# A change to a kernel

A Trainium2 kernel in Tile. Each change is traced through the code before it is run; then its result is given, and at the end why.

## The inputs

From the reference program:

~~~python
D_MODEL = 1024
BATCH = 1
SEQ = 256
DEPTH = 2
EPS = 1e-6
ROPE_THETA = 500000.0
Q_BLOCK = 128
D_FF = 2816
NEG_BIG = -1e30
FORCE_SCORE = 1e9
A_HEADS = 6
A_Q_RANK = 192
A_KV_RANK = 128
A_NOPE = 64
A_ROPE = 32
A_V = 64
B_HEADS = 6
B_KV_GROUPS = 2
B_HPG = B_HEADS // B_KV_GROUPS
B_DH = 64
B_ROT = B_DH // 4
CMP_LEN = 32
CMP_STRIDE = 16
SLC_LEN = 64
SLC_TOPN = 16
WINDOW = 512
C_HEADS = 4
C_DH = 32
C_ROT = C_DH // 4
MIX_WIDTH = A_HEADS * A_V + B_HEADS * B_DH + C_HEADS * 2 * C_DH
A_COLS = A_Q_RANK + A_KV_RANK + A_ROPE
B_COLS = B_HEADS * B_DH + 6 * B_KV_GROUPS * B_DH + 3 * B_HEADS
C_COLS = 3 * C_HEADS * 2 * C_DH
IN_COLS = A_COLS + B_COLS + C_COLS
DEPTH_2 = 1
D_MIX = 2 * D_MODEL
D_SSD = D_MIX // 2
D_SC = D_MIX - D_SSD
SSD_HEADDIM = 64
SSD_HEADS = D_SSD // SSD_HEADDIM
SSD_GROUPS = 4
SSD_HPG = SSD_HEADS // SSD_GROUPS
SSD_STATE = 128
SSD_CONV = 4
D_XBC = D_SSD + 2 * SSD_GROUPS * SSD_STATE
CHUNK = 128
SC_GROUPS = 16
SC_CONV = 3
N_META = 16
TOP_K = 2
def setup_inputs(seed=0):
    out = dict(first_inputs(seed))
    for name, value in second_inputs(seed + 1).items():
        if name != "x":
            out[name + "_2"] = value
    return out
def setup_inputs(seed=0):
    import zlib
    import numpy as np
    out = dict(_drawn_inputs(seed))
    spreads = {}
    factors = {'mla_q_norm': 6.252,
     'mla_kv_norm': 6.299,
     'nsa_pe_k': 5.56,
     'diff_sub_norm': 3.485,
     'ssd_conv_b_2': 2.965,
     'ssd_norm_2': 3.706,
     'sc_norm_2': 3.328,
     'norm_ffn_2': 3.145,
     'router_group_b_2': 4.363,
     'router_expert_b_2': 4.185,
     'norm_final_2': 2.833}
    for name, (base, spread) in spreads.items():
        noise = np.random.default_rng([zlib.crc32(name.encode()), seed]).standard_normal(out[name].shape)
        drawn = base * np.exp(spread * noise) if base else spread * noise
        out[name] = jnp.asarray(drawn.astype(out[name].dtype))
    for name, factor in factors.items():
        out[name] = (out[name] * factor).astype(out[name].dtype)
    return out
~~~

## The kernel

This version passes the check below. Parts that the changes do not touch are left out, as marked.

~~~python
import math
from contextlib import ExitStack, contextmanager
from itertools import zip_longest
import numpy as np
import concourse.bass as bass
import concourse.tile as tile
from concourse import mybir
from concourse.masks import make_identity
F32 = mybir.dt.float32
F32R = mybir.dt.float32r
BF = mybir.dt.bfloat16
I32 = mybir.dt.int32
AF = mybir.ActivationFunctionType
OP = mybir.AluOpType
X = mybir.AxisListType.X
T = 256
NM = 16
TM = T + NM
D = 1024
KD = 8
DFF = 2816
EPS = 1e-6
NEG = -1e30
class Block:
    def __init__(self, tc, a, out, ctx):
        self.tc, self.nc, self.a, self.out, self.ctx = tc, tc.nc, a, out, ctx
        ent = ctx.enter_context
        self.cp = ent(tc.tile_pool(name="consts", bufs=1))
        self.sp = ent(tc.tile_pool(name="small", bufs=1))
        self.wp = ent(tc.tile_pool(name="weights", bufs=1))
        ent(tc.nc.allow_non_contiguous_dma(reason="small vectors and column slices"))
    @contextmanager
    def phase(self, name, **banks):
        before = getattr(self, "ap", None)
        with ExitStack() as ctx:
            self.ap = self.pool(ctx, name)
            if banks:
                self.psum(ctx, name, **banks)
            yield
        self.ap = before
    def pool(self, ctx, name, **kw):
        return ctx.enter_context(self.tc.tile_pool(name=name, bufs=1, reuse_waits="tile", **kw))
    def psum(self, ctx, name, **banks):
        self.ps = self.pool(ctx, name + "_psum", space=bass.MemoryType.PSUM)
        self.banks = banks
    def dense_pools(self, ctx):
        self.xp = self.pool(ctx, "operands", side="right")
        self.wsp = self.pool(ctx, "split", side="right")
        self.rp = self.pool(ctx, "residual", side="right")
    def big(self, name, dt=F32, n=T):
        t = self.xp.tile([128, KD * TM], dt, name=name, tag="x", bufs=4)
        return t[:, :KD * n].rearrange("p (k n) -> p k n", n=n)
    def mm(self, out, lhsT, rhs, start=True, stop=True):
        return self.nc.tensor.matmul(out, lhsT, rhs, start=start, stop=stop, skip_group_check=True)
    def mm3(self, out, wh, wl, xh, xl, start, stop):
        self.mm(out, wh, xh, start, False)
        self.mm(out, wh, xl, False, False)
        self.mm(out, wl, xh, False, stop)
    def bank(self, tag, name):
        return self.ps.tile([128, 512], F32, name=name, tag=tag, bufs=self.banks[tag])
    def rsqrt(self, dst, v, n, p=128, eng=None, tag="nw"):
        nc = self.nc
        e = eng or nc.gpsimd
        seed = self.sp.tile([128, n], I32, name="seed", tag=f"{tag}i{n}", bufs=2)
        t = self.sp.tile([128, n], F32, name="nwt", tag=f"{tag}t{n}", bufs=2)
        y = self.sp.tile([128, n], F32, name="nwy", tag=f"{tag}y{n}", bufs=2)
# ... lines 67 to 69 left out
        for i in range(3):
            o = dst if i == 2 else y
            e.tensor_tensor(t, y, y, op=OP.mult)
            if e is nc.vector:
# ... lines 74 to 79 left out
    def load(self, segs, k, n, name="st"):
        st = self.wp.tile([128, 2048], F32, name=name, tag="st", bufs=4)
        v = st[:, :k * n].rearrange("p (k n) -> p k n", n=n)
        for c, src in segs:
            self.nc.sync.dma_start(v[:, :, c:c + src.shape[2]], src)
        return st, k, n
    def split(self, unit, by):
        st, k, n = unit
        sv = st[:, :k * n].rearrange("p (k n) -> p k n", n=n)
        out = []
        for i in range(2):
            kk, nn = (k, n // 2) if by == "n" else (k // 2, n)
            src = sv[:, :, i * nn:(i + 1) * nn] if by == "n" else sv[:, i * kk:(i + 1) * kk]
            hl = []
            for name in ("wh", "wl"):
                w = self.wsp.tile([128, 1024], F32R, name=name, tag=name, bufs=5)
                hl.append(w[:, :kk * nn].rearrange("p (k n) -> p k n", n=nn))
            self.nc.scalar.activation(hl[0], src, AF.Copy)
            self.nc.vector.tensor_sub(hl[1], src, hl[0].bitcast(F32))
            out.append(hl)
        return out
    def cols(self, w, *segs):
        wv = w.rearrange("(k p) c -> p k c", p=128)
        out, c = [], 0
        for a, b in segs:
            out.append((c, wv[:, :, a:b]))
            c += b - a
        return self.load(out, wv.shape[1], c)
    def rows(self, w, r0, k):
        return self.load([(0, w[r0:r0 + k * 128, :].rearrange("(k p) c -> p k c", p=128))], k, w.shape[1])
    def setup(self):
# ... lines 111 to 114 left out
        self.ident = cp.tile([128, 128], F32, name="ident")
        make_identity(nc, self.ident)
        self.identb = cp.tile([128, 128], BF, name="identb")
        nc.vector.tensor_copy(self.identb, self.ident)
        self.ones = cp.tile([128, 128], F32, name="ones")
# ... lines 120 to 122 left out
        self.xT = self.rp.tile([128, KD, T], F32, name="xT")
# ... lines 124 to 131 left out
    def vecs(self, name, rows_, eng=None):
# ... lines 133 to 137 left out
        o, at = 0, {}
# ... lines 139 to 145 left out
        v = self.cp.tile([128, 128], F32, name=name)
# ... lines 147 to 164 left out
    def operand(self, g, x, c0, c1, xh, xl):
        nc = self.nc
        for j in range(c0, c1):
            nc.scalar.activation(xh[:, j], x[:, j], AF.Copy, scale=g[:, j:j + 1])
            nc.vector.scalar_tensor_tensor(xl[:, j], x[:, j], g[:, j:j + 1], xh[:, j].bitcast(F32),
                                           op0=OP.mult, op1=OP.subtract)
    def xops(self):
        return self.big("xh", F32R), self.big("xl", F32R)
    def sumsq(self, x, ps_out, gain=None):
        nc = self.nc
        sq = self.big("sq")
        if gain is None:
            nc.scalar.activation(sq[:, 0:4], x[:, 0:4], AF.Square)
            nc.scalar.activation(sq[:, 4:8], x[:, 4:8], AF.Square)
        else:
            for k in range(KD):
                nc.scalar.activation(sq[:, k], x[:, k], AF.Square, scale=gain[:, k:k + 1])
        nc.vector.tensor_add(sq[:, 0:2], sq[:, 0:2], sq[:, 2:4])
        nc.vector.tensor_add(sq[:, 4:6], sq[:, 4:6], sq[:, 6:8])
        nc.vector.tensor_add(sq[:, 0:2], sq[:, 0:2], sq[:, 4:6])
        nc.vector.tensor_add(sq[:, 0], sq[:, 0], sq[:, 1])
        for t in range(2):
            self.mm(ps_out[:, t:t + 1], sq[:, 0, t * 128:(t + 1) * 128], self.ones[:, 0:1])
    def inv_rms(self, ps_ss, n, name="rr"):
        v = self.sp.tile([128, n], F32, name=name + "v", tag=f"rv{n}", bufs=2)
        r = self.sp.tile([128, n], F32, name=name, tag=f"rr{n}", bufs=2)
        self.nc.vector.tensor_scalar(v, ps_ss, 1.0 / D, EPS, op0=OP.mult, op1=OP.add)
        self.rsqrt(r[:], v[:], n)
        return r
    def bcast_rows(self, ps_out, r):
        for t in range(2):
            self.mm(ps_out[:, t * 128:(t + 1) * 128], r[:, t:t + 1].to_broadcast([128, 128]), self.ident)
    def ffn(self, l, which, xops, after, extra=None):
        with self.phase(f"ffn{l}{which}", A=4, B=2, C=2):
            self._ffn(l, which, xops, after, extra)
    def mixer(self, l, xops, after):
        with self.phase(f"mixer{l}", S=3, T=2, O=1, W=2):
            self._mixer(l, xops, after)
    def _ffn(self, l, which, xops, after, extra):
# ... lines 204 to 206 left out
        acc = [self.bank("A", f"acc{i}") for i in range(4)]
        NG = DFF // 256
        def load_gu(g):
            return [self.cols(w, (g * 256, g * 256 + 256)) for w in (wg, wu)]
        rB = ap.tile([128, T], F32, name="rB", tag="rB")
        def stats():
            self.sumsq(self.xT, acc[0][:, 0:2])
            r = self.inv_rms(acc[0][:, 0:2], 2)
            self.bcast_rows(acc[1][:, 0:T], r)
            nc.scalar.copy(rB, acc[1][:, 0:T])
        def gu(units):
            ps = []
            for i, u in enumerate(units):
                p = self.bank("BC"[i], "gu")
                ps.append(p)
                for f, (wh, wl) in enumerate(self.split(u, "n")):
                    o = p[:, f * T:(f + 1) * T]
                    for k in range(KD):
                        self.mm3(o, wh[:, k], wl[:, k], xh[:, k], xl[:, k],
                                 f == 0 and k == 0, f == 1 and k == KD - 1)
            return ps
        def act(ps):
            rb = rB[:, None, :].to_broadcast([128, 2, T])
            v = lambda p: p[:].rearrange("p (f t) -> p f t", f=2)
            gp = ap.tile([128, 2, T], F32, name="gp", tag="gp", bufs=2)
            th = ap.tile([128, 2, T], F32, name="th", tag="th", bufs=2)
            up = ap.tile([128, 2, T], F32, name="up", tag="up", bufs=2)
            hh = ap.tile([128, 2, T], F32R, name="hh", tag="hh", bufs=2)
            hl = ap.tile([128, 2, T], F32R, name="hl", tag="hl", bufs=2)
# ... lines 236 to 273 left out
    def mixer_setup(self):
        nc, cp, a = self.nc, self.cp, self.a
        self.vectors1()
        jp = cp.tile([128, 128], I32, name="jp")
        nc.gpsimd.iota(jp, pattern=[[1, 128]], base=0, channel_multiplier=-1)
        self.jp = jp
        self.maskb = cp.tile([128, 128], BF, name="maskb")
        nc.vector.tensor_scalar(self.maskb, jp, 0, NEG, op0=OP.is_gt, op1=OP.mult)
        cj = self.ap.tile([128, 2, 16], I32, name="cj")
        nc.gpsimd.iota(cj, pattern=[[-128, 2], [16, 16]], base=31, channel_multiplier=-1)
        self.cmask = cp.tile([128, 2, 16], BF, name="cmask")
# ... lines 285 to 291 left out
        pi = self.ap.tile([128, 2], I32, name="posi")
        nc.gpsimd.dma_start(pi, a["positions"].rearrange("o (t p) -> p (o t)", p=128))
        pf = self.ap.tile([128, 2], F32, name="posf")
        nc.vector.tensor_copy(pf, pi)
        fr = self.ap.tile([128, 16], F32, name="freq")
# ... lines 297 to 299 left out
        ang = self.ap.tile([128, 2, 2, 16], F32, name="ang")
        kk = self.ap.tile([128, 2, 16], F32, name="angk")
# ... lines 302 to 317 left out
        self.rt = cp.tile([128, 3, 2, 16], F32, name="rt")
# ... lines 319 to 321 left out
        for l in range(2):
            lq = self.ap.tile([128, 4, 32], F32, name=f"lq{l}")
# ... lines 324 to 326 left out
            e = cp.tile([128, 2], F32, name=f"le{l}")
# ... lines 328 to 330 left out
            n = cp.tile([128, 1], F32, name=f"nlam{l}")
            nc.vector.scalar_tensor_tensor(n, e[:, 1:2], -init, e[:, 0:1], op0=OP.add, op1=OP.subtract)
            self.nlam.append(n)
            g = cp.tile([128, 1], F32, name=f"subg{l}")
            nc.vector.tensor_scalar(g, self.v1[("sub", l)], 1.0 - init, None, op0=OP.mult)
            self.lam_init.append(g)
        self.ks = cp.tile([128, 16 + T], F32, name="ks")
        nc.vector.memset(self.ks[:, 0:16], 0.0)
    def rope(self, x, nh, r2, t):
        nc = self.nc
        st = 16 // r2
# ... lines 342 to 348 left out
        tmp = self.ap.tile([128, nh, 2, r2], F32, name="rtmp", tag="rope", bufs=2)
# ... lines 350 to 353 left out
    def _mixer(self, l, xops, after):
# ... lines 355 to 358 left out
        ACT = lambda o, i, **k: nc.scalar.activation(o, i, AF.Copy, **k)
        def tok(name, n, tag=None, bufs=1):
            return ap.tile([128, 2, n], F32, name=name, tag=tag or name, bufs=bufs)
# ... lines 362 to 377 left out
        def fetch(i):
            if i < len(groups):
                units[i] = self.cols(w_in, *groups[i][0])
        fetch(0)
        fetch(1)
        wm = self.wp.tile([128, 2048], F32, name="wm", tag="st", bufs=4)
# ... lines 384 to 390 left out
        phi = self.wp.tile([128, 2048], F32, name="phi", tag="st", bufs=4)
        phi = phi[:].rearrange("p (r e) -> p r e", r=16)
        w2 = ap.tile([128, 64], F32, name="w2", tag="w2")
# ... lines 394 to 427 left out
        ms = ap.tile([128, 4], F32, name="ms", tag="ms")
        scr = ap.tile([128, 192], F32, name="scr", tag="scr")
# ... lines 430 to 432 left out
        mv = ap.tile([128, 4], F32, name="mv", tag="mv")
        nc.vector.tensor_scalar(mv[:, 0:2], ms[:, 0:2], 1.0 / 192, EPS, op0=OP.mult, op1=OP.add)
        nc.vector.tensor_scalar(mv[:, 2:4], ms[:, 2:4], 1.0 / 128, EPS, op0=OP.mult, op1=OP.add)
        rq = ap.tile([128, 4], F32, name="rq", tag="rq")
# ... lines 437 to 448 left out
        cqT = ap.tile([128, 2, T], F32, name="cqT", tag="cqT")
        ckvT = ap.tile([128, T], F32, name="ckvT", tag="ckvT")
        KT = ap.tile([96, 6, T], F32, name="KT", tag="KT")
        QT = ap.tile([96, 6, T], F32, name="QT", tag="QT")
# ... lines 453 to 481 left out
        def transposes(blocks, name):
            p = self.bank("T", name)
            n = len(blocks) * 128
            for i, b in enumerate(blocks):
                tr(p[:, i * 128:(i + 1) * 128], b, ident)
            s = ap.tile([128, 384], F32, name="PT", tag="PT", bufs=4)
            return p, s, n
        def store_o(c, p):
            ACT(oh[:, c], p)
            nc.vector.tensor_sub(ol[:, c], p, oh[:, c].bitcast(F32))
        opair = {}
        def pv(h, c0, pt, v, first, last):
            if h % 2 == 0 and first:
                opair[c0] = self.bank("O", "opair")
            p = opair[c0]
            o = p[(h % 2) * 64:(h % 2) * 64 + 64]
            self.mm(o[:, 0:256], v[0], pt[:, 0:256], first, False)
            self.mm(o[:, 128:256], v[1], pt[:, 256:384], False, last)
        def softmax(s, P, segs, gate=None, low=None):
            n = len(segs)
            m = ap.tile([128, 2, n], F32, name="mx", tag=f"mx{n}", bufs=6)
# ... lines 503 to 514 left out
        def scale_rows(P, segs, r):
            for i, (d, _) in enumerate(segs):
                nc.vector.tensor_scalar(P[:, d], P[:, d], r[:, i:i + 1], None, op0=OP.mult)
        C0, C1 = slice(256, 384), slice(0, 256)
        SEGS = [(slice(0, 128), C0), (slice(128, 384), C1)]
        def scores(s, q, k, kw):
            self.mm(s[:, C1], q[1], k, True, False)
            self.mm(s[:, 128:256], self.identb, self.maskb, False, False)
            self.mm(s[:, C0], q[0], kw, False, False)
            self.mm(s[:, C0], self.identb, self.maskb, False, True)
        blocks = lambda P: [P[:, i * 128:(i + 1) * 128] for i in range(3)]
        halves = lambda v: [v[:, t * 128:(t + 1) * 128] for t in range(2)]
        for h in range(6):
            s = self.bank("S", "S")
            scores(s, halves(QT[:, h]), KT[:, h], KT[:, h, 0:128])
            P = ap.tile([128, 384], F32, name="P", tag="P", bufs=6)
# ... lines 531 to 546 left out
        Z = ap.tile([128, 4, 128], F32, name="Z", tag="cqT")
# ... lines 548 to 552 left out
        blk = ap.tile([128, 16, 4, 15], F32, name="blk", tag="qs")
# ... lines 554 to 561 left out
        h1 = ap.tile([128, 2, 30], F32, name="h1", tag="h1")
# ... lines 563 to 568 left out
        vcmp = ap.tile([16, 128], F32, name="vcmp", tag="vcmp")
# ... lines 570 to 575 left out
        qT = ap.tile([128, 3, T], F32, name="qT", tag="qT")
        kw = ap.tile([128, T], F32, name="kw", tag="kw")
# ... lines 578 to 588 left out
        th = ap.tile([128, 2, 18], F32, name="gth", tag="gth")
        nc.scalar.activation(th, hV[:, :, 384:402], AF.Tanh, scale=0.5)
        nc.vector.tensor_scalar(th, th, 0.5, 0.5, op0=OP.mult, op1=OP.add)
        gt = ap.tile([128, 6, 6], F32, name="gates", tag="gates")
# ... lines 593 to 596 left out
        SEGC = [(slice(384, 400), slice(272, 288)), (slice(400, 416), slice(0, 16)),
                (slice(0, 128), slice(288, 416)), (slice(128, 384), slice(16, 272))]
        for h in range(6):
# ... lines 600 to 610 left out
            P = ap.tile([128, 416], F32, name="P", tag="P", bufs=6)
# ... lines 612 to 615 left out
            cpt = ap.tile([16, T], F32, name="cpt", tag="cpt", bufs=2)
# ... lines 617 to 625 left out
            P = ap.tile([128, 384], F32, name="P", tag="P", bufs=6)
# ... lines 627 to 636 left out
        qC = ap.tile([128, 2, T], F32, name="qC", tag="qC")
        kC = ap.tile([128, 2, T], F32, name="kC", tag="kC")
# ... lines 639 to 648 left out
        for h in range(4):
            c = h // 2
            Ps = []
            for j in range(2):
# ... lines 653 to 655 left out
                P = ap.tile([128, 384], F32, name="P", tag="P", bufs=6)
# ... lines 657 to 668 left out
        sq = ap.tile([128, 8, 64], F32, name="dsq", tag="dsq")
        nc.scalar.activation(sq, po[:].rearrange("p (g c) -> p g c", c=64), AF.Square)
        sv = ap.tile([128, 8], F32, name="dsv", tag="dsv")
        nc.vector.reduce_sum(sv, sq, axis=X)
        nc.vector.tensor_scalar(sv, sv, 1.0 / 64, EPS, op0=OP.mult, op1=OP.add)
        rd = ap.tile([128, 8], F32, name="rd", tag="rd")
# ... lines 675 to 700 left out
    def part2_setup(self):
# ... lines 702 to 712 left out
        self.gfm = cp.tile([128, KD], F32, name="gfm")
        nc.vector.tensor_mul(self.gfm, self.v1["final_norm"], v["mix"])
        self.upper = cp.tile([128, 128], F32, name="upper")
        nc.vector.tensor_scalar(self.upper, self.jp, 0, None, op0=OP.is_ge)
        self.maskT = cp.tile([128, 128], BF, name="maskT")
        nc.vector.tensor_scalar(self.maskT, self.jp, 0, NEG, op0=OP.is_lt, op1=OP.mult)
        hb = self.hb = cp.tile([128, 3, 16], F32, name="hb")
# ... lines 720 to 723 left out
        nc.gpsimd.dma_start(mt, a["meta_tokens_2"])
        sq = self.big("msq").rearrange("p k t -> p (k t)")[0:NM, 0:D]
        mm = cp.tile([NM, 2], F32, name="mms")
        nc.scalar.activation(sq, mt, AF.Square, accum_out=mm[:, 0:1])
        nc.vector.tensor_scalar(mm[:, 0:1], mm[:, 0:1], 1.0 / D, EPS, op0=OP.mult, op1=OP.add)
        self.rsqrt(mm[:, 1:2], mm[:, 0:1], 1, p=NM)
# ... lines 730 to 733 left out
        self.mT = cp.tile([128, KD, NM], F32, name="mT")
        nc.vector.tensor_mul(self.mT, p[:, 0:KD * NM].rearrange("p (k m) -> p k m", m=NM),
                             v["mix"][:, :, None].to_broadcast([128, KD, NM]))
    def part2(self, xops, ctx):
        with ExitStack() as tail:
            self.tail = self.pool(tail, "tail", side="right")
            with self.phase("part2", P=3, S=2, M=3):
                rest = self._part2(xops)
            self.psum(ctx, "last", A=4, B=2, C=2)
            self.mp = self.pool(ctx, "experts")
            self.pieces, self.first, self.todo = 0, {}, list(self.loads(0))
            return rest()
    def _part2(self, xops):
# ... lines 747 to 750 left out
        ACT = lambda o, i, **k: nc.scalar.activation(o, i, AF.Copy, **k)
        gf = self.v1["final_norm"]
        O_XBC, O_DT, O_B, O_C, O_H = 1024, 3072, 3088, 4112, 5136
# ... lines 754 to 758 left out
        def unit(i):
            for j in range(len(units), min(i + 4, len(order) + 8)):
                if j < len(order):
                    units[j] = self.cols(w_in, (order[j][0], order[j][0] + order[j][1]))
                else:
                    units[j] = self.rows(a["w_out_2"][0], (j - len(order)) * 256, 2)
            return units[i]
# ... lines 766 to 770 left out
        tt = ap.tile([128, 2, 2], F32, name="tt", tag="tt")
# ... lines 772 to 774 left out
        R = ap.tile([128, 2], F32, name="R", tag="R")
# ... lines 776 to 780 left out
        rb = ap.tile([128, 2, T], F32, name="rb", tag="rb")
        nc.vector.tensor_copy(rb, pb[:].rearrange("p (i t) -> p i t", i=2))
        z = ap.tile([128, 2, D], F32, name="z", tag="z")
        for b in range(4):
# ... lines 785 to 793 left out
            for t in range(2):
                zv = z[:, t, b * 256:(b + 1) * 256]
                ACT(zv, p[:, t * 256:(t + 1) * 256], scale=R[:, t:t + 1])
                th = ap.tile([128, 256], F32, name="zth", tag="u", bufs=2)
# ... lines 798 to 802 left out
        for k in range(KD):
            u = ap.tile([128, T], F32, name="u", tag="u", bufs=2)
# ... lines 805 to 826 left out
        dr = ap.tile([16, TM], F32, name="dr", tag="dr")
# ... lines 828 to 833 left out
        dv = ap.tile([128, 6, 3, 16], F32, name="dv", tag="dv")
        dt, dA, ac, vv, ss, qq = (dv[:, i] for i in range(6))
# ... lines 836 to 840 left out
        nc.scalar.activation(ss, ss, AF.Exp, scale=-1.0)
        nc.vector.tensor_scalar(qq, ss, 2.0, None, op0=OP.add)
# ... lines 843 to 848 left out
        nc.vector.scalar_tensor_tensor(qq, qq, 1.0, ss, op0=OP.add, op1=OP.mult)
# ... lines 850 to 858 left out
        nac = ap.tile([128, 2, 16], F32, name="nac", tag="nac")
        eac = ap.tile([128, 2, 16], F32, name="eac", tag="eac")
        dec = ap.tile([128, 3, 16], F32, name="dec", tag="dec")
# ... lines 862 to 872 left out
        def conv(p, c, out):
            w = lambda k: v2["cw"][:, k * 16 + c:k * 16 + c + 1]
            t = ap.tile([128, TM], F32, name="cv", tag="cv", bufs=2)
            nc.scalar.activation(t, p[:, 0:TM], AF.Identity, bias=v2["cb"][:, c:c + 1], scale=w(3))
            for s in (1, 2, 3):
                nc.vector.scalar_tensor_tensor(t[:, s:], p[:, 0:TM - s], w(3 - s), t[:, s:], op0=OP.mult, op1=OP.add)
            th = ap.tile([128, TM], F32, name="cth", tag="cth", bufs=2)
            nc.scalar.activation(th, t, AF.Tanh)
            nc.vector.scalar_tensor_tensor(out, th, 1.0, t, op0=OP.add, op1=OP.mult)
        BC = ap.tile([128, 8, TM], F32, name="BC", tag="BC")
# ... lines 883 to 891 left out
        btok = ap.tile([128, 512], F32, name="btok", tag="btok")
        bmeta = ap.tile([NM, 512], F32, name="bmeta", tag="bmeta")
        ACT(btok, pt)
        ACT(bmeta, pm[0:NM])
        xdt = ap.tile([128, 2, D], F32, name="xdt", tag="xdt")
        y = self.tail.tile([128, 2, D], F32, name="y", tag="y")
        xdm = ap.tile([NM, D], F32, name="xdm", tag="xdm")
        heads = lambda v: v.rearrange("p (h c) -> p h c", c=64)
        for i in range(9, 13):
# ... lines 901 to 903 left out
            for f in range(2):
                xs = ap.tile([128, TM], F32, name="xs", tag="xs", bufs=2)
# ... lines 906 to 920 left out
        ssq = ap.tile([128, 2, 4], F32, name="ssq", tag="ssq")
        def ssd(g):
# ... lines 923 to 937 left out
            xd = ap.tile([128, 256], F32, name="xd", tag="xd")
            nc.vector.tensor_mul(heads(xd[:]), heads(xdt[:, 0, cs]), dec[:, 0, hs, None].to_broadcast([128, 4, 64]))
            self.mm(ps[:, 256:512], btok[:, ns], xd, False)
            prev = ap.tile([128, 2, 256], F32, name="prev", tag="prev", bufs=2)
# ... lines 942 to 945 left out
            for t in range(2):
                L = ap.tile([128, 4, 128], F32, name="L", tag="L", bufs=2)
# ... lines 948 to 957 left out
                yo = ap.tile([128, 256], F32, name="yo", tag="yo", bufs=2)
# ... lines 959 to 965 left out
        def operand_T(srcs, c, gains, hi, lo):
            p = self.bank(bt[1], "yT")
            for i in range(2):
                for t in range(2):
                    tr(p[:, i * T + t * 128:i * T + t * 128 + 128], srcs(t, i), ident)
            for i in range(2):
                g = gains[:, c + i:c + i + 1]
                ACT(hi[:, c + i], p[:, i * T:(i + 1) * T], scale=g)
                nc.vector.scalar_tensor_tensor(lo[:, c + i], p[:, i * T:(i + 1) * T], g, hi[:, c + i].bitcast(F32),
                                               op0=OP.mult, op1=OP.subtract)
        vh, vl = self.big("vh", F32R), self.big("vl", F32R)
        def short_conv(b):
            pcs = proj(13 + 3 * b)
            cc = tp.tile([128, 2, TM], F32, name="cc", tag="cc")
# ... lines 980 to 983 left out
            for f in range(2):
                j = 2 * b + f
                nc.vector.tensor_mul(cc[:, f], cc[:, f], phs[f][:, 0:TM])
                v = tp.tile([128, T], F32, name="v", tag="v", bufs=4)
# ... lines 988 to 996 left out
        def short_norm(b, vs):
            p = self.bank(bt[1], "vt")
            for t in range(2):
                for f in range(2):
                    c = t * 256 + f * 128
                    tr(p[:, c:c + 128], vs[f][:, t * 128:(t + 1) * 128], ident)
            gv = tp.tile([128, 8, 64], F32, name="gv", tag="gv", bufs=2)
            pg = p[:].rearrange("p (u c) -> p u c", c=64)
            nc.scalar.activation(gv, pg, AF.Square)
            sv = tp.tile([128, 8], F32, name="sv", tag="svc", bufs=2)
            rg = tp.tile([128, 8], F32, name="rg", tag="rgc", bufs=2)
            nc.vector.reduce_sum(sv, gv, axis=X)
            nc.vector.tensor_scalar(sv, sv, 1.0 / 64, EPS, op0=OP.mult, op1=OP.add)
            self.rsqrt(rg[:], sv[:], 8, eng=nc.vector)
            nc.vector.tensor_mul(gv, pg, rg[:, :, None].to_broadcast([128, 8, 64]))
            gt = gv[:].rearrange("p (t f u) c -> p t f (u c)", t=2, f=2)
            operand_T(lambda t, i: gt[:, t, i], 2 * b, v2["vn"], vh, vl)
# ... lines 1014 to 1021 left out
        sv = tp.tile([128, 8], F32, name="sv", tag="sv")
        rg = tp.tile([128, 8], F32, name="rg", tag="rg")
        nc.vector.tensor_scalar(sv, ssq[:].rearrange("p t g -> p (t g)"), 1.0 / 1024, EPS, op0=OP.mult, op1=OP.add)
        def rest():
            bt[:] = ["B", "C"]
            last = short_conv(3)
            self.rsqrt(rg[:], sv[:], 8)
            for t in range(2):
                for g in range(4):
                    yv = y[:, t, g * 256:(g + 1) * 256]
                    nc.vector.tensor_scalar(yv, yv, rg[:, t * 4 + g:t * 4 + g + 1], 0.5, op0=OP.mult, op1=OP.mult)
            short_norm(*pend)
            self.prefetch(6)
            yh, yl = self.big("yh", F32R), self.big("yl", F32R)
            acc = [[self.bank("A", f"h2_{t}{i}") for i in range(2)] for t in range(2)]
            for t in range(2):
                for k in range(KD):
                    self.mm(acc[t][k // 4][:, (k % 4) * 128:(k % 4) * 128 + 128],
                            self.xT[:, k, t * 128:(t + 1) * 128], ident, k % 4 == 0, False)
            for c in range(0, KD, 2):
                operand_T(lambda t, i: y[:, t, (c + i) * 128:(c + i + 1) * 128], c, v2["sn"], yh, yl)
            for i in range(8):
                if i == 1:
                    short_norm(*last)
                w = self.split(unit(len(order) + i), "k")
                for k, t in ((0, 0), (0, 1), (1, 0), (1, 1)) if i < 7 else ((0, 0), (1, 0), (0, 1), (1, 1)):
                    c, (wh, wl) = 2 * i + k, w[k]
                    hi, lo = ((yh, yl) if c < KD else (vh, vl))
                    ts = slice(t * 128, (t + 1) * 128)
                    for x_, w_ in ((hi, wh), (hi, wl), (lo, wh)):
                        for half in range(2):
                            self.mm(acc[t][half], x_[:, c % KD, ts], w_[:, 0, half * 512:(half + 1) * 512],
                                    False, i == 7 and k == 1)
                self.prefetch(3 if i < 3 else 0)
            return acc
        return rest
    def moe_setup(self):
        nc, cp = self.nc, self.cp
        self.below = cp.tile([128, 128], BF, name="below")
        nc.vector.tensor_scalar(self.below, self.jp, 0, None, op0=OP.is_gt)
        self.onesb = cp.tile([128, 128], BF, name="onesb")
        nc.vector.memset(self.onesb, 1.0)
        si = self.ap.tile([128, 64], I32, name="sloti")
        nc.gpsimd.iota(si, pattern=[[1, 64]], base=1, channel_multiplier=0)
        self.slot = cp.tile([128, 64], F32, name="slot")
        nc.vector.tensor_copy(self.slot, si)
        self.w4 = cp.tile([128, 4], F32, name="w4")
        for i in range(4):
            nc.vector.memset(self.w4[:, i:i + 1], 4.0 - i)
        gw = self.gw = cp.tile([128, KD, 20], F32, name="gw")
        rv = lambda n: self.a[n][0].rearrange("(k p) e -> p k e", p=128)
        nc.gpsimd.dma_start(gw[:, :, 0:4], rv("router_group_w_2"))
        nc.gpsimd.dma_start(gw[:, :, 4:20], rv("router_expert_w_2"))
        nc.vector.tensor_mul(gw, gw, self.v1["ffn"][:, :, None].to_broadcast([128, KD, 20]))
        rb = self.rbias = cp.tile([128, 20], F32, name="rbias")
        nc.gpsimd.dma_start(rb[:, 0:4], self.a["router_group_b_2"].to_broadcast([128, 4]))
        nc.gpsimd.dma_start(rb[:, 4:20], self.a["router_expert_b_2"].to_broadcast([128, 16]))
    def loads(self, p):
        a = self.a
        wg, wu, wd = (a[f"expert_w_{n}_2"][0] for n in ("gate", "up", "down"))
        for key, src, n in (("g", wg, 256), ("u", wu, 256), ("d", wd, 128)):
            for q in range(4):
                for e in range(2):
                    yield (key, e, q), src[2 * p + e, q * n:(q + 1) * n, :].rearrange("(k p) c -> p k c", p=128)
    def prefetch(self, n=24):
        for key, src in self.todo[:n]:
            self.first[key] = self.piece(src)
        del self.todo[:n]
    def piece(self, src):
        i = self.pieces % (self.FIRST + self.EARLY + 8 + self.LATE)
        self.pieces += 1
        if i < self.FIRST:
            w = self.mp.tile([128, 1024], F32, name="mw", tag="mw", bufs=self.FIRST)[:]
        elif i < self.FIRST + self.EARLY:
            w = self.ap.tile([128, 1024], F32, name="me", tag="me", bufs=self.EARLY)[:]
        elif i < self.FIRST + self.EARLY + 8:
            half = (i - self.FIRST - self.EARLY) % 2
            if half == 0:
                self.st = self.wp.tile([128, 2048], F32, name="ms", tag="st", bufs=4)
            w = self.st[:, half * 1024:][:, 0:1024]
        else:
            w = self.late_slot()[:]
        w = w.rearrange("p (k n) -> p k n", n=src.shape[2])
        self.nc.sync.dma_start(w, src)
        return w
    FIRST, EARLY, LATE = 16, 6, 7
    def late_slot(self):
        return self.ap.tile([128, 1024], F32, name="ml", tag="ml", bufs=self.LATE)
    def moe(self, acc):
        with self.phase("moe"):
            self._moe(acc)
    def _moe(self, acc):
        nc, a, ap, tr, tc = self.nc, self.a, self.ap, self.nc.tensor.transpose, self.tc
        ident = self.ident
        V = nc.vector
        ACT = lambda o, i, **k: nc.scalar.activation(o, i, AF.Copy, **k)
        def load_pair(p):
            return {key: self.piece(src) for key, src in self.loads(p)}
        junk = ap.tile([128, 512], F32, name="junk", tag="junk")
        ss = ap.tile([128, 4], F32, name="mss", tag="mss")
        r = ap.tile([128, 2], F32, name="mr", tag="mr")
        sm = ap.tile([128, 512], F32, name="route", tag="route")
        self.prefetch()
        hT = [self.late_slot()[:].rearrange("p (k t) -> p k t", k=4) for _ in range(2)]
        hh = ap.tile([128, 2, D], F32R, name="hh", tag="hh")
        gB = ap.tile([128, D], F32, name="gB", tag="gB")
        identr = ap.tile([128, 128], F32R, name="identr", tag="identr")
        h2 = ap.tile([128, 2, D], F32, name="h2", tag="xg")
        units = self.first
        def sumsq(t, half):
            nc.scalar.activation(junk, acc[t][half], AF.Square, accum_out=ss[:, half * 2 + t:half * 2 + t + 1])
        def inv():
            V.tensor_add(ss[:, 0:2], ss[:, 0:2], ss[:, 2:4])
            V.tensor_scalar(ss[:, 0:2], ss[:, 0:2], 1.0 / D, EPS, op0=OP.mult, op1=OP.add)
            self.rsqrt(r[:], ss[:, 0:2], 2, eng=V)
        for t in range(2):
            V.tensor_copy(h2[:, t, 0:512], acc[t][0])
            (nc.scalar.copy if t else V.tensor_copy)(h2[:, t, 512:1024], acc[t][1])
            sumsq(t, 0)
            sumsq(t, 1)
            for k in range(0, KD, 4):
                p = self.bank("BC"[k // 4], "h2T")
                for i in range(4):
                    tr(p[:, i * 128:(i + 1) * 128], h2[:, t, (k + i) * 128:(k + i + 1) * 128], ident)
                (nc.scalar.copy if t and k else V.tensor_copy)(hT[k // 4][:, :, t * 128:(t + 1) * 128],
# ... lines 1147 to 1149 left out
        for t in range(2):
            for k in range(KD):
                self.mm(p[:, t * 20:(t + 1) * 20], hT[k // 4][:, k % 4, t * 128:(t + 1) * 128], self.gw[:, k],
                        t == 0 and k == 0, k == KD - 1)
        hl = ap.tile([128, 2, D], F32R, name="hl", tag="hl")
        nc.gpsimd.dma_start(gB, a["norm_final_2"][None, :].to_broadcast([128, D]))
        for t in range(2):
            ACT(hh[:, t], h2[:, t])
            nc.gpsimd.tensor_sub(hl[:, t], h2[:, t], hh[:, t].bitcast(F32))
        at = [0]
        def small(*shape):
            n = int(np.prod(shape))
            v = sm[:, at[0]:at[0] + n]
            at[0] += n
            names = "abcd"[:len(shape)]
            if len(shape) == 1:
                return v
            return v.rearrange(f"p ({' '.join(names)}) -> p {' '.join(names)}", **dict(zip(names, shape)))
# ... lines 1168 to 1176 left out
        def first_max(x, n):
            m, s, k, o = small(n), small(n, 4), small(n), small(n, 4)
            V.reduce_max(m, x, axis=X)
            yield m, o
            V.tensor_tensor(s, x, b4(m, n), op=OP.is_equal)
            yield
            V.tensor_mul(s, s, w4(n))
            yield
            V.reduce_max(k, s, axis=X)
            yield
            V.tensor_tensor(o, s, b4(k, n), op=OP.is_equal)
        (m1, o1), (gm, og) = list(zip_longest(first_max(el, 8), first_max(gl, 2)))[0]
        e2, o2e = small(8, 4), small(8, 4)
        V.scalar_tensor_tensor(e2, o1, NEG, el, op0=OP.mult, op1=OP.add)
# ... lines 1191 to 1195 left out
        Ab = ap.tile([128, 2, 16], BF, name="Ab", tag="Ab")
# ... lines 1197 to 1209 left out
        most = ap.tile([128, 1], I32, name="most", tag="most")
        V.tensor_copy(most, mc)
        def gather(q):
            S = ap.tile([128, 2, 4, 64], F32R, name="S", tag="S")
            for t in range(2):
                for e in range(4):
                    V.tensor_scalar(S[:, t, e], self.slot, rk[:, t, 4 * q + e:4 * q + e + 1], None, op0=OP.is_equal)
            S = S[:].rearrange("p t e s -> p t (e s)")
            xg = ap.tile([128, KD, 256], F32, name="xg", tag="xg")
            for k in range(0, KD, 2):
                p = self.bank("BC"[k // 2 % 2], "xgp")
                for i in range(2):
                    for t in range(2):
                        for h in (hh, hl):
                            self.mm(p[:, i * 256:(i + 1) * 256], h[:, t, (k + i) * 128:(k + i + 1) * 128], S[:, t],
                                    i == 0 and t == 0 and h is hh, i == 1 and t == 1 and h is hl)
                V.tensor_mul(xg[:, k:k + 2], p[:].rearrange("p (k s) -> p k s", k=2),
                             self.v1["ffn"][:, k:k + 2, None].to_broadcast([128, 2, 256]))
            return S, xg
        S, xg = gather(0)
        V.reduce_sum(gs, dd, axis=X)
        V.reciprocal(gs, gs)
        V.tensor_mul(gs, gs, r)
        gw = small(2, 4)
# ... lines 1234 to 1237 left out
        V.tensor_scalar(w1, e2, 1.0, None, op0=OP.add)
# ... lines 1239 to 1248 left out
        acc = [[self.bank("A", f"moe{t}{i}") for i in range(2)] for t in range(2)]
        V.tensor_copy(identr, ident)
        for t in range(2):
            for half in range(2):
                for h in (hh, hl):
                    self.mm(acc[t][half], identr, h[:, t, half * 512:(half + 1) * 512], h is hh, False)
        def round_(units, S, xg, last):
            def slots(q):
                p = self.bank("B", "stp")
                o = (q % 2) * 128
                for t in range(2):
                    tr(p[:, t * 128:(t + 1) * 128], S[:, t, o:o + 128].bitcast(F32), ident)
                for t in range(2):
                    self.mm(p[:, 256:273], S[:, t, o:o + 128].bitcast(F32), Wc[:, t], False, t == 1)
                ST = ap.tile([128, T], F32R, name="ST", tag="ST", bufs=2)
                rc = ap.tile([128, 2], F32, name="rc", tag="rc", bufs=2)
                nc.scalar.copy(ST, p[:, 0:T])
                V.tensor_copy(rc[:, 0:1], p[:, 256:257])
                for e in range(2):
                    s = slice(e * 64, e * 64 + 64)
                    V.tensor_scalar(rc[s, 1:2], p[s, 257 + 2 * q + e:258 + 2 * q + e], rc[s, 0:1], None, op0=OP.mult)
                return ST, rc
            def add(q, ST, ys):
                for t in range(2):
                    for half in range(2):
                        for i in range(2):
                            self.mm(acc[t][half], ST[:, t * 128:(t + 1) * 128], ys[half][i], False, last and q == 7)
            pend = None
            for q in range(8):
                ST, rc = slots(q)
                pg, pu = self.bank("B", "gate"), self.bank("C", "up")
                for key, o in (("g", pg), ("u", pu)):
# ... lines 1281 to 1285 left out
                th = ap.tile([128, 512], F32, name="mth", tag="mth")
                nc.scalar.activation(th, pg, AF.Tanh, scale=rc[:, 0:1])
                V.scalar_tensor_tensor(th, th, 1.0, pg, op0=OP.add, op1=OP.mult)
                V.tensor_mul(th, th, pu)
                cur = units
                if q < 7:
                    units = load_pair(q + 1)
                if pend:
                    add(*pend)
                if q % 2 and q < 7:
                    S, xg = gather(q // 2 + 1)
                ht = ap.tile([128, 4, 128], F32, name="ht", tag="ht")
                for i in range(2):
                    p = self.bank("BC"[i], "hTp")
                    for k in range(2):
                        tr(p[:, k * 128:(k + 1) * 128], th[:, (2 * i + k) * 128:(2 * i + k + 1) * 128], ident)
                    pv = p[:, 0:256].rearrange("p (k s) -> p k s", k=2)
                    (V.tensor_copy if i else nc.scalar.copy)(ht[:, 2 * i:2 * i + 2], pv)
                py = [self.bank("B", "y0"), self.bank("C", "y1")]
                for k in range(4):
                    for half in range(2):
                        for e in range(2):
                            s = slice(e * 64, e * 64 + 64)
                            self.mm(py[half][s], ht[:, k, s],
                                    cur["d", e, k][:, 0, half * 512:(half + 1) * 512], k == 0, k == 3)
                ys = []
                for half in range(2):
                    yh = ap.tile([128, 512], F32R, name="ysh", tag=f"ysh{half}")
                    yl = ap.tile([128, 512], F32R, name="ysl", tag=f"ysl{half}")
                    ACT(yh, py[half], scale=rc[:, 1:2])
                    V.scalar_tensor_tensor(yl, py[half], rc[:, 1:2], yh[:].bitcast(F32), op0=OP.mult, op1=OP.subtract)
                    ys.append((yh, yl))
                pend = (q, ST, ys)
            add(*pend)
        round_(units, S, xg, True)
# ... lines 1321 to 1326 left out
        for half, t in ((0, 0), (0, 1), (1, 0)):
            sumsq(t, half)
        sq = ap.tile([128, 512], F32, name="sq", tag="mth")
        h3 = ap.tile([128, 512], F32, name="h3", tag="ht")
        V.tensor_copy(h3, acc[1][1])
        V.scalar_tensor_tensor(sq, h3, 1.0, acc[1][1], op0=OP.mult, op1=OP.mult, accum_out=ss[:, 3:4])
        inv()
        for t in range(2):
            for half in range(2):
                o = ap.tile([128, 512], F32, name="o", tag=f"ys{'hl'[half]}{t}")
                c = slice(half * 512, (half + 1) * 512)
                if half:
                    ACT(o, acc[t][half], scale=r[:, t:t + 1])
                    (V if t else nc.gpsimd).tensor_mul(o, o, gB[:, c])
                else:
                    V.scalar_tensor_tensor(o, acc[t][half], r[:, t:t + 1], gB[:, c], op0=OP.mult, op1=OP.mult)
                (nc.scalar if half else nc.sync).dma_start(self.out[0, t * 128:(t + 1) * 128, c], o)
def build(tc, a, out):
    with ExitStack() as ctx:
        b = Block(tc, a, out, ctx)
        with ExitStack() as dense:
            b.dense_pools(dense)
            with b.phase("first", B=2, C=2):
                b.setup()
            def later():
                with b.phase("setup"):
                    b.mixer_setup()
                    b.part2_setup()
                    b.moe_setup()
            steps = []
            for l in range(2):
                steps += [("ffn1_norm", l, lambda l, x, f: b.ffn(l, 1, x, f, None if l else later)),
                          ("mix_norm", l, b.mixer),
                          ("ffn2_norm", l, lambda l, x, f: b.ffn(l, 2, x, f))]
# ... lines 1361 to 1365 left out
                def after(bank):
                    if not nxt:
                        nxt.append(b.xops())
                    b.operand(gain(i + 1), b.xT, 2 * bank, 2 * bank + 2, *nxt[0])
# ... lines 1370 to 1373 left out
_INS = [
# ... lines 1375 to 1382 left out
def kernel(**inputs):
# ... lines 1384 to 1387 left out
    for name in _INS:
        x = np.ascontiguousarray(inputs[name])
        arrays[name] = x
        args[name] = nc.dram_tensor(name, x.shape, mybir.dt.from_np(x.dtype), kind="ExternalInput").ap()
    out = nc.dram_tensor("out_0", (1, T, D), F32, kind="ExternalOutput").ap()
# ... lines 1393 to 1397 left out
~~~

## The check

Each version is built for the chip and then run in the instruction-level simulator with its race detector on. The run must end, and the outputs must be finite and agree with the reference within bounds. A version can fail by a data race, a semaphore race, a deadlock, NaN or inf, wrong values, a read of memory that it has not written, or a refusal by the build. The simulator fills memory that was never written with NaN and refuses most reads of bytes that still belong to an earlier tile. Tile gives a tile its slot at its first write; tiles of one tag take their slots in the order in which the code first writes them, while other ready work may be reordered; a deadlock over slots is found when the kernel is built. The race detector takes semaphore waits and drains, with what follows from them, as order. Queue order serves between TensorE's matmuls and transposes, except in the row-tile case below; on another engine it does not order a compute instruction's write after an earlier compute instruction's read, whatever the distance. It also counts as data races, when nothing orders them, two engines on one PSUM bank and 32-partition quadrant, reads included; two matmuls from different row tiles of one tiling mode into one bank and quadrant; and two Pool instructions in which different Q7 cores both read or both write the same 16 partitions, the cores being counted from each operand's start partition. A wait on an engine's compute instruction covers its earlier compute instructions. Most reads of SBUF or PSUM bytes last written under another tensor's name are refused, padding included.

## Change 1, to the kernel above

~~~diff
--- before.py
+++ after.py
@@ -46,7 +46,8 @@
     def dense_pools(self, ctx):
         self.xp = self.pool(ctx, "operands", side="right")
         self.wsp = self.pool(ctx, "split", side="right")
-        self.rp = self.pool(ctx, "residual", side="right")
+        self.residual = ctx.enter_context(ExitStack())
+        self.rp = self.pool(self.residual, "residual", side="right")
     def big(self, name, dt=F32, n=T):
         t = self.xp.tile([128, KD * TM], dt, name=name, tag="x", bufs=4)
         return t[:, :KD * n].rearrange("p (k n) -> p k n", n=n)
@@ -742,7 +743,11 @@
             self.psum(ctx, "last", A=4, B=2, C=2)
             self.mp = self.pool(ctx, "experts")
             self.pieces, self.first, self.todo = 0, {}, list(self.loads(0))
-            return rest()
+            rest = rest()
+            next(rest)
+        self.residual.close()
+        self.ep = self.pool(ctx, "experts2")
+        return next(rest)
     def _part2(self, xops):
         nc, a, ap, tr = self.nc, self.a, self.ap, self.nc.tensor.transpose
         ident, v2 = self.ident, self.v2
@@ -1043,6 +1048,7 @@
             for i in range(8):
                 if i == 1:
                     short_norm(*last)
+                    yield
                 w = self.split(unit(len(order) + i), "k")
                 for k, t in ((0, 0), (0, 1), (1, 0), (1, 1)) if i < 7 else ((0, 0), (1, 0), (0, 1), (1, 1)):
                     c, (wh, wl) = 2 * i + k, w[k]
@@ -1052,8 +1058,8 @@
                         for half in range(2):
                             self.mm(acc[t][half], x_[:, c % KD, ts], w_[:, 0, half * 512:(half + 1) * 512],
                                     False, i == 7 and k == 1)
-                self.prefetch(3 if i < 3 else 0)
-            return acc
+                self.prefetch(3 if i < 3 else 7 if i == 3 else 0)
+            yield acc
         return rest
     def moe_setup(self):
         nc, cp = self.nc, self.cp
@@ -1093,7 +1099,7 @@
         if i < self.FIRST:
             w = self.mp.tile([128, 1024], F32, name="mw", tag="mw", bufs=self.FIRST)[:]
         elif i < self.FIRST + self.EARLY:
-            w = self.ap.tile([128, 1024], F32, name="me", tag="me", bufs=self.EARLY)[:]
+            w = self.ep.tile([128, 1024], F32, name="me", tag="me", bufs=self.EARLY)[:]
         elif i < self.FIRST + self.EARLY + 8:
             half = (i - self.FIRST - self.EARLY) % 2
             if half == 0:
@@ -1104,7 +1110,7 @@
         w = w.rearrange("p (k n) -> p k n", n=src.shape[2])
         self.nc.sync.dma_start(w, src)
         return w
-    FIRST, EARLY, LATE = 16, 6, 7
+    FIRST, EARLY, LATE = 16, 7, 6
     def late_slot(self):
         return self.ap.tile([128, 1024], F32, name="ml", tag="ml", bufs=self.LATE)
     def moe(self, acc):
@@ -1117,19 +1123,21 @@
         ACT = lambda o, i, **k: nc.scalar.activation(o, i, AF.Copy, **k)
         def load_pair(p):
             return {key: self.piece(src) for key, src in self.loads(p)}
+        hh = ap.tile([128, 2, D], F32R, name="hh", tag="hh")
         junk = ap.tile([128, 512], F32, name="junk", tag="junk")
         ss = ap.tile([128, 4], F32, name="mss", tag="mss")
         r = ap.tile([128, 2], F32, name="mr", tag="mr")
         sm = ap.tile([128, 512], F32, name="route", tag="route")
-        self.prefetch()
-        hT = [self.late_slot()[:].rearrange("p (k t) -> p k t", k=4) for _ in range(2)]
-        hh = ap.tile([128, 2, D], F32R, name="hh", tag="hh")
+        hT = ap.tile([128, KD, T], F32, name="hT", tag="ys")
+        hl = ap.tile([128, 2, D], F32R, name="hl", tag="hl")
         gB = ap.tile([128, D], F32, name="gB", tag="gB")
+        th = ap.tile([128, 512], F32, name="th", tag="th")
         identr = ap.tile([128, 128], F32R, name="identr", tag="identr")
         h2 = ap.tile([128, 2, D], F32, name="h2", tag="xg")
+        self.prefetch()
         units = self.first
-        def sumsq(t, half):
-            nc.scalar.activation(junk, acc[t][half], AF.Square, accum_out=ss[:, half * 2 + t:half * 2 + t + 1])
+        def sumsq(t, half, j=junk):
+            nc.scalar.activation(j, acc[t][half], AF.Square, accum_out=ss[:, half * 2 + t:half * 2 + t + 1])
         def inv():
             V.tensor_add(ss[:, 0:2], ss[:, 0:2], ss[:, 2:4])
             V.tensor_scalar(ss[:, 0:2], ss[:, 0:2], 1.0 / D, EPS, op0=OP.mult, op1=OP.add)
@@ -1137,21 +1145,20 @@
         for t in range(2):
             V.tensor_copy(h2[:, t, 0:512], acc[t][0])
             (nc.scalar.copy if t else V.tensor_copy)(h2[:, t, 512:1024], acc[t][1])
-            sumsq(t, 0)
+            sumsq(t, 0, th if t else junk)
             sumsq(t, 1)
             for k in range(0, KD, 4):
                 p = self.bank("BC"[k // 4], "h2T")
                 for i in range(4):
                     tr(p[:, i * 128:(i + 1) * 128], h2[:, t, (k + i) * 128:(k + i + 1) * 128], ident)
-                (nc.scalar.copy if t and k else V.tensor_copy)(hT[k // 4][:, :, t * 128:(t + 1) * 128],
+                (nc.scalar.copy if t and k else V.tensor_copy)(hT[:, k:k + 4, t * 128:(t + 1) * 128],
                                                                p[:].rearrange("p (k t) -> p k t", k=4))
         inv()
         p = self.bank("B", "logits")
         for t in range(2):
             for k in range(KD):
-                self.mm(p[:, t * 20:(t + 1) * 20], hT[k // 4][:, k % 4, t * 128:(t + 1) * 128], self.gw[:, k],
+                self.mm(p[:, t * 20:(t + 1) * 20], hT[:, k, t * 128:(t + 1) * 128], self.gw[:, k],
                         t == 0 and k == 0, k == KD - 1)
-        hl = ap.tile([128, 2, D], F32R, name="hl", tag="hl")
         nc.gpsimd.dma_start(gB, a["norm_final_2"][None, :].to_broadcast([128, D]))
         for t in range(2):
             ACT(hh[:, t], h2[:, t])
@@ -1272,7 +1279,7 @@
                 for t in range(2):
                     for half in range(2):
                         for i in range(2):
-                            self.mm(acc[t][half], ST[:, t * 128:(t + 1) * 128], ys[half][i], False, last and q == 7)
+                            self.mm(acc[t][half], ST[:, t * 128:(t + 1) * 128], ys[:, half, i], False, last and q == 7)
             pend = None
             for q in range(8):
                 ST, rc = slots(q)
@@ -1283,7 +1290,7 @@
                             s = slice(e * 64, e * 64 + 64)
                             c = (q % 2) * 128 + e * 64
                             self.mm(o[s], xg[:, k, c:c + 64], units[key, e, k // 2][:, k % 2], k == 0, k == KD - 1)
-                th = ap.tile([128, 512], F32, name="mth", tag="mth")
+                th = ap.tile([128, 512], F32, name="th", tag="th")
                 nc.scalar.activation(th, pg, AF.Tanh, scale=rc[:, 0:1])
                 V.scalar_tensor_tensor(th, th, 1.0, pg, op0=OP.add, op1=OP.mult)
                 V.tensor_mul(th, th, pu)
@@ -1308,13 +1315,11 @@
                             s = slice(e * 64, e * 64 + 64)
                             self.mm(py[half][s], ht[:, k, s],
                                     cur["d", e, k][:, 0, half * 512:(half + 1) * 512], k == 0, k == 3)
-                ys = []
+                ys = ap.tile([128, 2, 2, 512], F32R, name="ys", tag="ys")
                 for half in range(2):
-                    yh = ap.tile([128, 512], F32R, name="ysh", tag=f"ysh{half}")
-                    yl = ap.tile([128, 512], F32R, name="ysl", tag=f"ysl{half}")
+                    yh, yl = ys[:, half, 0], ys[:, half, 1]
                     ACT(yh, py[half], scale=rc[:, 1:2])
-                    V.scalar_tensor_tensor(yl, py[half], rc[:, 1:2], yh[:].bitcast(F32), op0=OP.mult, op1=OP.subtract)
-                    ys.append((yh, yl))
+                    V.scalar_tensor_tensor(yl, py[half], rc[:, 1:2], yh.bitcast(F32), op0=OP.mult, op1=OP.subtract)
                 pend = (q, ST, ys)
             add(*pend)
         round_(units, S, xg, True)
@@ -1326,14 +1331,15 @@
                 round_(units, *gather(0), True)
         for half, t in ((0, 0), (0, 1), (1, 0)):
             sumsq(t, half)
-        sq = ap.tile([128, 512], F32, name="sq", tag="mth")
+        sq = ap.tile([128, 512], F32, name="sq", tag="th")
         h3 = ap.tile([128, 512], F32, name="h3", tag="ht")
         V.tensor_copy(h3, acc[1][1])
         V.scalar_tensor_tensor(sq, h3, 1.0, acc[1][1], op0=OP.mult, op1=OP.mult, accum_out=ss[:, 3:4])
         inv()
+        os = ap.tile([128, 2, 2, 512], F32, name="os", tag="ys")
         for t in range(2):
             for half in range(2):
-                o = ap.tile([128, 512], F32, name="o", tag=f"ys{'hl'[half]}{t}")
+                o = os[:, t, half]
                 c = slice(half * 512, (half + 1) * 512)
                 if half:
                     ACT(o, acc[t][half], scale=r[:, t:t + 1])
~~~

### Trace

1. The diff, hunk by hunk.
- `dense_pools`: the `residual` pool (holding `xT`, right side) goes on its own nested `ExitStack`.
- `part2`: `rest()` becomes a generator, run to its first yield inside `tail`. Then `residual` is closed, `experts2` opened on `ctx`, and the generator resumed.
- `rest`: a `yield` at i == 1 after `short_norm(*last)`. `prefetch` gets 7 at i == 3, and the end is `yield acc`.
- `piece`: tag `me` moves from `self.ap` to `self.ep`. `EARLY, LATE` go from 6, 7 to 7, 6.
- `_moe`: `hT` leaves two `ml` slots for one 8 KiB tile of tag `ys`. `hh`, `hl`, `th` are declared earlier, and `sumsq` gains an output argument.
- `round_`: four `ysh/ysl` tiles become one `ys` tile. Tag `mth` becomes `th`, and the final outputs become slices of `os`, tag `ys`.

2. Pool nesting. The right side opens as operands, split, residual, then tail. `self.residual.close()` stands after the `with ExitStack() as tail` body, so the right side pops tail and then residual. When `dense` exits later, the nested stack is already empty. On the left, `experts` is followed by `experts2` on the same `ctx`, and the `moe` phase opens above both. LIFO holds on both sides.

3. Does anything read `xT` or a tail tile after the close? `xT` is read by the identity matmuls `self.xT[:, k, t * 128:(t + 1) * 128]` before the loop. `y` is read by `operand_T` before the loop. The `last` tiles are read by `short_norm(*last)`, immediately before the yield. After it come `self.split(unit(...))` (`wp`, `wsp`) and matmuls on `yh, yl, vh, vl` (`xp`). `_moe` starts from `acc` in PSUM. No late reader exists in the printed lines.

4. Generator control. `rest = rest()` creates it. The first `next` does `bt[:] = ["B", "C"]`, `prefetch(6)`, i = 0 with `prefetch(3)`, and i = 1 up to the yield. `self.ep` is assigned before the second `next`, which ends at `yield acc`, and `return next(rest)` hands that back. Are pieces of tag `me` requested before `ep` exists? By the first yield 9 pieces are taken, all below 16, so all are `mw`.

5. Piece counts. 6 + 3 + 3 + 3 = 15 after i = 2. At i = 3, seven more are pieces 15 to 21: 15 is `mw`, 16 to 21 are `me`. The `_moe` call `self.prefetch()` takes 22 (`me`, the seventh) and 23 (`st`, half = (23 - 16 - 7) % 2 = 0). Piece 24, the first of pair 1, is half 1 of the same `self.st`. The cycle is 16 + 7 + 8 + 6 = 37, as before.

6. Can the shared `st` tile (23, 24) deadlock? Its slot is wanted by (60, 61), issued by `load_pair(2)` at q = 1. Piece 23 is read by the down matmuls at q = 0, piece 24 by the gate matmuls at q = 1, which precede that load in the code. Worst case in general: a piece at offset 23 of pair P shares with one 36 earlier, which is offset 11 of pair P - 1, a gate or up piece already read. A middle trip: piece 97 (pair 4) waits for 60 and 61 (pair 2). No cycle.

7. Round boundaries. One round takes 192 pieces, and 192 mod 37 = 7, an `mw` index. A second round meets `st` first at 208 with half = 0, opening its own tile. The lines that drive further rounds are left out. Starts at 192, 384 and 576 are at 7, 14 and 21, none inside an `st` tile.

8. DMA ordering at i = 3. The seven loads may land on bytes of the old part2, tail or residual tiles, so their slots wait for those readers. Those readers are transposes and matmuls already issued, and none needs a later load. `unit(len(order) + 4)` brings the last `st` unit behind them on the sync queue, which delays it without a cycle. The waits come from tile lifetimes.

9. Tag `ys`, one slot. `hT` is fully written by eight-block copies: `hT[:, k:k + 4, t * 128:(t + 1) * 128]` for k in 0, 4 and t in 0, 1. The logits matmuls read it. `ys` of q = 0 is first written later. At q = 1, `add(*pend)` reads `ys` of q = 0 before the new tile is created. At q = 7 the trailing `add(*pend)` reads the last one before `os`. Each new first write follows the old readers in code, so the slot wait is satisfiable.

10. Operands. `yh` is `[128, 512]` F32R written by ScalarE from PSUM. `yl` reads its F32 view, one PSUM input, SBUF out. `ys[:, half, i]` is the same 512-column moving operand as before. `hT` stays F32 with F32 `gw`. `os[:, t, half]` is written by ScalarE or VectorE before GpSimd, VectorE and the DMA use it.

11. `th` at the top of `_moe` is written by `sumsq(1, 0, th)` and read by nobody. `round_` binds its own `th` and takes the slot afterwards. `junk` serves the other sums. Columns of `ss` stay 0, 2 for t = 0 and 1, 3 for t = 1.

12. Space in moe. Before: `me` 24, `ml` 28, `ys*` 8, `mth` 2 KiB. After: 28, 24, 8, 2. Equal.

13. Space in the second half of `rest`. Left: `st` 32768, `mw` 65536, `me` 28672. Right: operands 4 x 8704 = 34816, split 10 x 4096 = 40960. Sum 202752. The Trainium skill's SBUF page puts usable space near 208 KiB, 212992 bytes, leaving 10240 for consts and small.

14. Printed consts: ident 512, identb 256, ones 512, jp 512, maskb 256, cmask 64, rt 384, six small ones 192, ks 1088, gfm 32, upper 512, maskT 256, hb 192, mms 32, mT 512, below and onesb 512, slot 256, w4 32, gw 640, rbias 96: 6848. Each `vecs` call adds 512, with four likely. The small pool, with widths 1, 2, 4, 8 in three tags of two buffers plus `rv`, `rr`, is near 900. That gives about 9.8 KB against 10240. Left-out lines may add a tile, so this closes only narrowly.

15. Is the old version a bound? It held residual 8192 plus tail: y 8192, cc 2176, v 4096, gv 4096 and small ones, with no `me`: about 200990. The new sum is about 1.8 KB higher, so the old fit does not prove the new one. The count in step 14 does, as far as it is printed.

16. Weighing. Order, lifetimes, slot cycles and values close. The riskiest new access is the early `me` load into space freed by `xT` and tail; it is closed by the last reads standing before `yield` and by slot waits. The remaining doubt is a build refusal for space. The forecast is a pass, with that refusal as the main alternative.

Verdict before the run: it passes the check (chance of passing: 74 in 100).

### Result

The version passed the check.

## Why change 1 passed

A near version deadlocked:

~~~text
DeadlockException: Deadlock detected!
Tile me_15597 (needed by I-15598, InstDMACopy from kernel.py::1111) is waiting for a slot of tag 'me' (without tag= or offset=, a tile's tag is its name) of pool 'experts2' (bufs=7); all of that tag's slots are held by me_15069, me_15071, me_15073, me_15075, me_15077, me_15079, me_15227.
Tile ms_15611 (needed by I-15612, InstDMACopy from kernel.py::1111) is waiting for a slot of tag 'st' of pool 'weights' (bufs=4); all of that tag's slots are held by ms_15229, ms_15463, ms_15466, ms_15469.
[cut]
~~~

From that version to this one:

~~~diff
--- before.py
+++ after.py
@@ -1132,11 +1132,10 @@
         hl = ap.tile([128, 2, D], F32R, name="hl", tag="hl")
         gB = ap.tile([128, D], F32, name="gB", tag="gB")
-        fill = ap.tile([128, 512], F32, name="th", tag="th")
+        th = ap.tile([128, 512], F32, name="th", tag="th")
         identr = ap.tile([128, 128], F32R, name="identr", tag="identr")
         h2 = ap.tile([128, 2, D], F32, name="h2", tag="xg")
         self.prefetch()
         units = self.first
-        def sumsq(t, half):
-            j = fill if t > half else junk
+        def sumsq(t, half, j=junk):
             nc.scalar.activation(j, acc[t][half], AF.Square, accum_out=ss[:, half * 2 + t:half * 2 + t + 1])
         def inv():
@@ -1147,5 +1146,5 @@
             V.tensor_copy(h2[:, t, 0:512], acc[t][0])
             (nc.scalar.copy if t else V.tensor_copy)(h2[:, t, 512:1024], acc[t][1])
-            sumsq(t, 0)
+            sumsq(t, 0, th if t else junk)
             sumsq(t, 1)
             for k in range(0, KD, 4):
~~~

The easiest break is the single slot of tag `th`. The declaration at the top of `_moe`, `th = ap.tile([128, 512], F32, name="th", tag="th")`, is written once, by `sumsq(t, 0, th if t else junk)`, before `round_` creates its own `th`. The sums after the rounds call `sumsq(t, half)` and take the default `j=junk`, so the first tile is finished before `round_` needs the slot.

In the near version `j = fill if t > half else junk` also applied to those later sums. The trip `(half, t) = (0, 1)` writes `fill` again after the rounds. `fill` then holds the slot across them, while the first `th` of `round_` must be written before that late sum. That is a cycle.

The printed message names only `me` and `st`; the `th` wait is likely in the cut part. The printed waits fit as consequences. Pieces 16 to 22 fill the seven `me` slots and 23 is in `ms_15229`. All are down weights of pair 0, whose matmuls need `ht`, which comes from `th`. The `me` requests of pair 2 therefore wait as well; the `st` request waits too, with the other three slots held by gate weights of pair 1. The deciding rule is Tile's slot lifetime: a tile gets its slot at its first write, as stated in the check, and holds it until its last access, a write included, has finished. The code supplies the one-slot pool and the late write.

On a chip. No chip run of this version is shown, and a pass in the simulator leaves that open.

The trace in hindsight. The forecast was right. Step 11 decided it with "`junk` serves the other sums", though it did not walk the three late calls; step 16 ranked the early `me` load as riskiest instead. Step 8 is false in "Those readers are transposes and matmuls already issued": `nc.vector.tensor_scalar(yv, yv, ...)` also reads `y`, on VectorE. Its finding stands, since those instructions too precede the loads and need none of them. Step 9 is false in "eight-block copies": `hT[:, k:k + 4, t * 128:(t + 1) * 128]` covers four 128-column blocks, and four such copies fill the tile. Its finding that `hT` is fully written stands. The piece counts (9, 15, 21, 23), 192 mod 37 = 7, 202752, 10240 and 6848 recount correctly. Step 14 guessed the number of `vecs` calls, and step 7 rested partly on left-out round lines. The result settles the space doubt and shows no slot cycle at build.

To carry over. When a helper borrows a tile from a one-slot tag as scratch, list every later call of the helper and check that none writes that tile again after another tile of the tag needs the slot.
